# A change to a kernel

A Trainium2 kernel in Tile. Each change is traced through the code before it is run; then its result is given, and at the end why.

## The inputs

From the reference program:

~~~python
D_MODEL = 1024
BATCH = 1
SEQ = 2048
DEPTH = 1
N_MIXERS = 2
MLSTM_HEADS = 4
MLSTM_DK = 128
MLSTM_DV = D_MODEL // MLSTM_HEADS
MLSTM_CHUNK = 128
QK_WIDTH = MLSTM_HEADS * MLSTM_DK
V_WIDTH = MLSTM_HEADS * MLSTM_DV
N_GATE_COLS = 4 * MLSTM_HEADS
MLSTM_IN_WIDTH = 2 * QK_WIDTH + 2 * V_WIDTH + N_GATE_COLS
FORGET_BIAS = 3.0
POOL_WINDOWS = (2, 4, 8, 16)
POOL_GROUPS = len(POOL_WINDOWS)
POOL_GROUP_WIDTH = D_MODEL // POOL_GROUPS
D_FF = 4 * D_MODEL
PLE_DIM = 256
N_MLSTM_LAYERS = (DEPTH + N_MIXERS - 1) // N_MIXERS
N_POOL_LAYERS = DEPTH // N_MIXERS
EPS = 1e-6
kernel_name = 'hybrid_mlstm_pool_encoder'
_drawn_inputs = setup_inputs
def setup_inputs(seed: int = 0) -> dict:
    key = jax.random.key(seed)
    ks = jax.random.split(key, 24)
    def nrm(k, shape, fan_in):
        return jax.random.normal(k, shape, jnp.float32) * (fan_in ** -0.5)
    def gain(k, shape):
        return 1.0 + 0.05 * jax.random.normal(k, shape, jnp.float32)
    nA, nB = N_MLSTM_LAYERS, N_POOL_LAYERS
    gate_base = jnp.array([0.0, FORGET_BIAS, 0.0, FORGET_BIAS], jnp.float32)[None, :, None]
    return {
        'x': jax.random.normal(ks[0], (BATCH, SEQ, D_MODEL), jnp.float32),
        'p': jax.random.normal(ks[1], (DEPTH, BATCH, SEQ, PLE_DIM), jnp.float32),
        'norm_mix': gain(ks[2], (DEPTH, D_MODEL)),
        'norm_mlp': gain(ks[3], (DEPTH, D_MODEL)),
        'norm_ple': gain(ks[4], (DEPTH, D_MODEL)),
        'norm_final': gain(ks[5], (D_MODEL,)),
        'mlstm_w_in': nrm(ks[6], (nA, D_MODEL, MLSTM_IN_WIDTH), D_MODEL),
        'mlstm_b_gates': gate_base + 0.1 * jax.random.normal(ks[7], (nA, 4, MLSTM_HEADS), jnp.float32),
        'mlstm_head_norm': gain(ks[8], (nA, V_WIDTH)),
        'mlstm_w_out': nrm(ks[9], (nA, V_WIDTH, D_MODEL), V_WIDTH),
        'pool_w_in': nrm(ks[10], (nB, D_MODEL, D_MODEL), D_MODEL),
        'pool_w_grp': nrm(ks[11], (nB, POOL_GROUPS, POOL_GROUP_WIDTH, POOL_GROUP_WIDTH), POOL_GROUP_WIDTH),
        'pool_scale': gain(ks[12], (nB, D_MODEL)),
        'pool_w_out': nrm(ks[13], (nB, D_MODEL, D_MODEL), D_MODEL),
        'mlp_w1': nrm(ks[14], (DEPTH, D_MODEL, D_FF), D_MODEL),
        'mlp_w2': nrm(ks[15], (DEPTH, D_FF, D_MODEL), D_FF),
        'ple_w': nrm(ks[16], (DEPTH, PLE_DIM, D_MODEL), PLE_DIM),
        'ple_gate_w': nrm(ks[17], (DEPTH, D_MODEL, D_MODEL), D_MODEL),
        'ple_gate_b': 0.02 * jax.random.normal(ks[18], (DEPTH, D_MODEL), jnp.float32),
    }
def setup_inputs(seed=0):
    import zlib
    import numpy as np
    out = dict(_drawn_inputs(seed))
    spreads = {}
    factors = {'norm_ple': 23.113, 'ple_gate_b': 57.812}
    for name, (base, spread) in spreads.items():
        noise = np.random.default_rng([zlib.crc32(name.encode()), seed]).standard_normal(out[name].shape)
        drawn = base * np.exp(spread * noise) if base else spread * noise
        out[name] = __import__('jax').numpy.asarray(drawn.astype(out[name].dtype))
    for name, factor in factors.items():
        out[name] = (out[name] * factor).astype(out[name].dtype)
    return out
~~~

## The kernel

This version passes the check below. Parts that the changes do not touch are left out, as marked.

~~~python
from contextlib import ExitStack
import concourse.bass as bass
import concourse.tile as tile
from concourse import mybir
from concourse.masks import make_identity
from concourse._compat import with_exitstack
F32 = mybir.dt.float32
F32R = mybir.dt.float32r
AF = mybir.ActivationFunctionType
ALU = mybir.AluOpType
AX = mybir.AxisListType
PSUM = bass.MemoryType.PSUM
DRAM = bass.MemoryType.DRAM
P = 128
S = 2048
D = 1024
KD = D // P
NC = S // P
H = 4
# ... lines 20 to 25 stand in the diff
NH = 46
NEG = -1.0e30
QC, KC, VC, OC, GC = 0, 512, 1024, 2048, 3072
@with_exitstack
def hybrid_mlstm_kernel(
    ctx: ExitStack,
    tc: tile.TileContext,
    x: bass.AP,
# ... lines 34 to 48 left out
):
    nc = tc.nc
    x, p, out = x[0], p[0, 0], out[0]
    w_in, w_out, w1, w2, ple_w, gate_w = (w[0] for w in (w_in, w_out, w1, w2, ple_w, gate_w))
    const = ctx.enter_context(tc.tile_pool(name="const", bufs=1))
    dram = ctx.enter_context(tc.tile_pool(name="dram", bufs=1, space=DRAM))
    psm = ctx.enter_context(tc.tile_pool(name="psm", bufs=1, space=PSUM))
    sb = ctx.enter_context(tc.tile_pool(name="sb", bufs=1))
    def ps_mm(name):
        return psm.tile([P, 512], F32, tag="mm", bufs=4, name=name)
    def ps_tr(name):
        return psm.tile([P, 512], F32, tag="tr", bufs=3, name=name)
    def ps_s(name):
        return psm.tile([P, 512], F32, tag="s", bufs=1, name=name)
    def Ht(name, shape, dt=F32):
# ... lines 64 to 84 stand in the diff
    in_d = dram.tile([NC, 2, H, P], F32, name="in_d")
    dc_d = dram.tile([P], F32, name="dc_d")
# ... lines 87 to 97 stand in the diff
    def rstd(ss, n):
# ... lines 99 to 106 stand in the diff
        V.tensor_tensor(y, y, t, op=ALU.mult)
        return y
    def small(nm, bufs=3):
        return sb.tile([P, 8], F32, tag=nm, bufs=bufs, name=nm)
    def mm3(ps, lh, ll, rh, rl, first, last):
        TE.matmul(ps, lh, rh, start=first, stop=False)
        TE.matmul(ps, lh, rl, start=False, stop=False)
        TE.matmul(ps, ll, rh, start=False, stop=last)
    class Weight:
        def __init__(self, src, shape):
            self.src, self.shape = src, shape
        def dma(self):
            self.st = Ht("wst", self.shape)
            SP.dma_start(self.st, self.src)
        def prep(self):
            self.hi = Ht("whi", self.shape, F32R)
            self.lo = Ht("wlo", self.shape, F32R)
            split(self.hi, self.lo, self.st)
            self.st = None
    def cols_w(w, c0, n=P):
        return Weight(w[:, c0:c0 + n].rearrange("(k p) n -> p k n", p=P), [P, KD, n])
    def rows_w(w, r0):
        return Weight(w[r0:r0 + P, :], [P, D])
# ... lines 130 to 154 stand in the diff
                for j in range(4):
                    t = Ht("raw", [P, D])
                    SP.dma_start(t, self.load(j))
                    self.raw.append(t)
        def norm(self):
            ss = small("ss")
            self.xs = []
            for j in range(4):
                xs = Ht("xs", [P, D])
                A.activation(xs, self.raw[j], AF.Square, scale=1.0 / 32.0, accum_out=ss[:, j:j + 1])
                self.xs.append(xs)
            r = rstd(ss[:, :4], 4)
            for j in range(4):
                V.tensor_scalar_mul(self.xs[j], self.raw[j], r[:, j:j + 1])
        def tr(self, k):
            pt = ps_tr("pt")
            for j in range(4):
                TE.transpose(pt[:, j * P:(j + 1) * P], self.xs[j][:, k * P:(k + 1) * P], ident)
            t = Ht("xT", [P, 2, 512], F32R)
# ... lines 174 to 190 stand in the diff
            if gsb[blk] is None:
                gsb[blk] = Ht("gsb", [P, 1024])
# ... lines 193 to 199 stand in the diff
    def feat_group(w, pr, evac, c0):
# ... lines 201 to 207 stand in the diff
        def f(ps, c0):
            t = St("ev", [P, 4, P])
            pv = ps.rearrange("p (c t) -> p c t", t=P)
            if qk == 0:
                A.activation(t, pv, AF.Copy, scale=DK ** -0.5)
            else:
                V.tensor_copy(t, pv)
            SP.dma_start(kq_d[c0:c0 + 4, :, qk, h, :].rearrange("c p t -> p c t"), t)
        return f
# ... lines 217 to 223 stand in the diff
    def slab_job(prs, blk, col, evac):
        w = cols_w(w_in, col)
        return Job([feat_group(w, prs[s], evac, blk * 8 + s * 4) for s in range(2)], [w])
    def v_job(prs, blk, half):
        ws = [Weight(
            w_in[kk * 256:(kk + 1) * 256, VC + half * 512:VC + (half + 1) * 512].rearrange("(k p) n -> p k n", p=P),
            [P, 2, 512]) for kk in range(4)]
        def group(tt):
            def f():
                ps = ps_mm("psv")
                pr = prs[tt // 4]
# ... lines 235 to 250 stand in the diff
    def gate_prep():
        for blk in range(2):
            SP.dma_start(g_d[:, blk * 1024:(blk + 1) * 1024], gsb[blk][0:32])
        ga = Ht("ga", [P, 8, P])
        gb_ = Ht("gb", [P, 8, P])
        z = lambda i: (ga if i < 8 else gb_)[:, i % 8, :]
        sm = sb.tile([P, 16], F32, tag="gsm", name="sm")
        bi, bf = sm[:, 0:1], sm[:, 1:2]
        for d in range(2):
            for gi in range(2):
# ... lines 261 to 263 left out
                for hl in range(2):
                    r0 = hl * 16 + (2 * d + gi) * 4
                    SP.dma_start(
                        z(gi * 2 + hl)[64 * d:64 * d + 64, :],
                        g_d[r0:r0 + 4, :].rearrange("h (c t) -> (h c) t", t=P))
        I, F = z(4), z(5)
        V.scalar_tensor_tensor(I, z(0), bi, z(1), op0=ALU.add, op1=ALU.add)
# ... lines 271 to 279 stand in the diff
        V.tensor_tensor(ln, ln, dn, op=ALU.subtract)
        lf = z(8)
        V.scalar_tensor_tensor(lf, F, 0.0, ln, op0=ALU.min, op1=ALU.subtract)
        def dirs(ap):
            return ap[0:64], ap[64:128, ::-1]
        b, g = z(9), z(10)
        for o_, l_, n_ in zip(dirs(b), dirs(lf), dirs(ones)):
            V.tensor_tensor_scan(o_, n_, l_, 0.0, op0=ALU.mult, op1=ALU.add)
        V.tensor_tensor(g, I, b, op=ALU.subtract)
        gmax = sm[:, 2:3]
        V.tensor_reduce(gmax, g, axis=AX.X, op=ALU.max)
# ... lines 291 to 303 left out
        m0 = sm[:, 3:4]
        SP.dma_start(m0[0:64], rec[0:4, 2, 0:NC])
        SP.dma_start(m0[64:128], rec[32:36, 2, 1:NC + 1])
        ml, nml = sm[:, 4:5], sm[:, 5:6]
        V.tensor_tensor(ml, m0, gmax, op=ALU.max)
        V.tensor_scalar_mul(nml, ml, -1.0)
        M, nM = z(11), z(12)
        for (o_, g_, i_) in zip(dirs(M), dirs(g), (m0[0:64], m0[64:128])):
# ... lines 312 to 329 stand in the diff
        for j, dst in enumerate((gcol, wcol, ecol)):
# ... lines 331 to 377 stand in the diff
            c = self.c
            self.kq = Ht("kq", [P, 2, H, P])
            SP.dma_start(self.kq, kq_d[c])
            self.mb = Ht("mb", [P, 2, H, P])
# ... lines 382 to 391 stand in the diff
            SP.dma_start(self.og, og_d[c])
            self.xt = Ht("xt", [P, D])
            SP.dma_start(self.xt, x[c * P:(c + 1) * P, :])
        def scores(self):
            c = self.c
            self.pS = ps_s("pS")
# ... lines 398 to 430 stand in the diff
            for d in range(2):
                den = nt[d][:, :, DV]
                r = rd[:, d * H:(d + 1) * H]
                V.scalar_tensor_tensor(r, den, -1.0, den, op0=ALU.mult, op1=ALU.max)
                V.tensor_tensor(r, r, cols(ecol, d, c), op=ALU.max)
            V.reciprocal(rd, rd)
            ss = small("ssh")
            jk = Ht("jk", [P, H, DV])
            for h in range(H):
                a, b = nt[0][:, h, 0:DV], nt[1][:, h, 0:DV]
# ... lines 441 to 448 stand in the diff
            hf = self.hr.rearrange("p h v -> p (h v)")
            self.hi = Ht("hThi", [P, KD, P], F32R)
            self.lo = Ht("hTlo", [P, KD, P], F32R)
            for g4 in range(2):
                pt = ps_tr("pth")
                for j in range(4):
                    k = g4 * 4 + j
# ... lines 456 to 462 stand in the diff
            for k in range(KD):
                mm3(ps, self.hi[:, k], self.lo[:, k], wo[k].hi[:, sl], wo[k].lo[:, sl], k == 0, k == KD - 1)
            V.tensor_tensor(self.xt[:, sl], ps, self.xt[:, sl], op=ALU.add)
            if n == 1:
                SP.dma_start(h1_d[self.c], self.xt)
    NF = DFF // P
    FB = 2
    class Mlp:
        def __init__(self, blk):
            self.blk = blk
            self.acc = [None] * 8
            self.preps = [Prep(None, gains["mlp"], raws=[]) for _ in range(2)]
        def load(self, sub):
            for j in range(sub * 4, sub * 4 + 4):
                a = Ht("acc", [P, D])
                SP.dma_start(a, h1_d[self.blk * 8 + j])
                self.acc[j] = a
# ... lines 480 to 489 stand in the diff
                t = Ht("hd", [P, 2, 512], F32R)
                split(t[:, 0], t[:, 1], r)
                hd[sub] = t
            return f
        def g2(self, ws, hds, tt, n):
            def f():
                ps = ps_mm("ps2")
                sl = slice(n * 512, (n + 1) * 512)
                tk = slice((tt % 4) * P, (tt % 4 + 1) * P)
                for i, w in enumerate(ws):
                    hd = hds[i][tt // 4]
                    mm3(ps, hd[:, 0, tk], hd[:, 1, tk], w.hi[:, sl], w.lo[:, sl], i == 0, i == len(ws) - 1)
                a = self.acc[tt]
                V.tensor_tensor(a[:, sl], a[:, sl], ps, op=ALU.add)
            return f
        def store(self, tt):
            def f():
                SP.dma_start(h2_d[tt], self.acc[tt])
            return f
        def jobs(self):
            js = []
            for fb in range(NF // FB):
# ... lines 512 to 515 left out
                g = []
                for tt in range(8):
                    for n in range(2):
                        g.append(self.g2(w2s, hds, tt, n))
                    if fb == NF // FB - 1 and self.blk == 0:
                        g.append(self.store(tt))
                js.append(Job(g, w2s))
# ... lines 523 to 529 stand in the diff
        def dma(self):
            if self.h2 is None:
                self.h2 = Ht("h2", [P, D])
                SP.dma_start(self.h2, h2_d[self.t])
            self.p = St("p", [P, PLE])
            SP.dma_start(self.p, p[self.t * P:(self.t + 1) * P, :])
        def square(self, ss):
            self.xs = Ht("xs", [P, D])
            A.activation(self.xs, self.h2, AF.Square, scale=1.0 / 32.0, accum_out=ss)
        def scale(self, r):
            V.scalar_tensor_tensor(self.xs, self.h2, r, rowc["ple"], op0=ALU.mult, op1=ALU.mult)
        def transposes(self):
            self.hi = Ht("eThi", [P, KD, P], F32R)
            self.lo = Ht("eTlo", [P, KD, P], F32R)
            for g4 in range(2):
                pt = ps_tr("pte")
                for j in range(4):
                    k = g4 * 4 + j
                    TE.transpose(pt[:, j * P:(j + 1) * P], self.xs[:, k * P:(k + 1) * P], ident)
                ks = slice(g4 * 4, g4 * 4 + 4)
                split(self.hi[:, ks], self.lo[:, ks], pt.rearrange("p (k t) -> p k t", t=P))
            self.pT = St("pT", [P, 2, 2, P], F32R)
            pt = ps_tr("ptp")
            for j in range(2):
                TE.transpose(pt[:, j * P:(j + 1) * P], self.p[:, j * P:(j + 1) * P], ident)
            split(self.pT[:, 0], self.pT[:, 1], pt[:, 0:256].rearrange("p (k t) -> p k t", t=P))
        def half(self, n):
            if n == 0:
                self.g = Ht("g", [P, D])
            sl = slice(n * 512, (n + 1) * 512)
            pg = ps_mm("pg")
            for k in range(KD):
                mm3(pg, self.hi[:, k], self.lo[:, k], wgt[k].hi[:, sl], wgt[k].lo[:, sl], k == 0, k == KD - 1)
            pl = ps_mm("pl")
            for k in range(2):
# ... lines 565 to 571 stand in the diff
            self.y = Ht("y", [P, D])
            A.activation(self.y, self.g, AF.Square, scale=1.0 / 32.0, accum_out=ss)
        def fin(self, r):
            V.scalar_tensor_tensor(self.y, self.g, r, rowc["nf"], op0=ALU.mult, op1=ALU.mult)
            SP.dma_start(out[self.t * P:(self.t + 1) * P, :], self.y)
    pa = {b: [Prep(lambda j, b=b, s=s: x[(b * 8 + s * 4 + j) * P:(b * 8 + s * 4 + j + 1) * P, :], gains["mix"])
              for s in range(2)] for b in range(2)}
    jobs = {}
    seq = []
    for b in (1, 0):
        jobs[b, "v"] = [v_job(pa[b], b, half) for half in range(2)]
        jobs[b, "k"] = [slab_job(pa[b], b, KC + h * P, kq_evac(0, h)) for h in range(H)]
# ... lines 584 to 598 stand in the diff
        gates(pa[0][0], 0, 0), gates(pa[0][1], 0, 1), gate_prep] + (u0g := list(u0.groups))[4:]
    bw = []
    for c in range(NC - 1, 0, -1):
# ... lines 602 to 620 stand in the diff
            G.memset(m, 0.0)
            sgn = 1 if d == 0 else -1
            G.affine_select(out=m, in_=m, pattern=[[sgn, P]], compare_op=ALU.is_ge,
                            fill=NEG, base=0, channel_multiplier=-sgn)
            masks.append(m)
    mk_masks()
# ... lines 627 to 692 stand in the diff
            a.square(ss[:, 0:1])
        if b is not None:
            b.fin_square(ss[:, 1:2])
        lo = 0 if a is not None else 1
        hi = 2 if b is not None else 1
        r = rstd(ss[:, lo:hi], hi - lo)
        if a is not None:
# ... lines 700 to 708 stand in the diff
        if t + 1 < NC:
            toks[t + 1].transposes()
        a = toks[t + 2] if t + 2 < NC else None
        b = toks[t - 1] if t > 0 else None
        toks[t].half(0)
        if a or b:
            pair_norms(a, b)
# ... lines 716 to 719 left out
def kernel(**inputs):
# ... lines 721 to 725 left out
    for name in _INS:
        a = _np.ascontiguousarray(inputs[name])
        arrays[f"in_{name}"] = a
        args.append(nc.dram_tensor(f"in_{name}", a.shape, mybir.dt.from_np(a.dtype), kind="ExternalInput").ap())
# ... lines 730 to 734 left out
~~~

## The check

Each version is built for the chip and then run in the instruction-level simulator with its race detector on. The run must end, and the outputs must be finite and agree with the reference within bounds. A version can fail by a data race, a semaphore race, a deadlock, NaN or inf, wrong values, a read of memory that it has not written, or a refusal by the build. The simulator fills memory that was never written with NaN and refuses most reads of bytes that still belong to an earlier tile. Tile gives a tile its slot at its first write; tiles of one tag take their slots in the order in which the code first writes them, while other ready work may be reordered; a deadlock over slots is found when the kernel is built. The race detector takes semaphore waits and drains, with what follows from them, as order. Queue order serves between TensorE's matmuls and transposes, except in the row-tile case below; on another engine it does not order a compute instruction's write after an earlier compute instruction's read, whatever the distance. It also counts as data races, when nothing orders them, two engines on one PSUM bank and 32-partition quadrant, reads included; two matmuls from different row tiles of one tiling mode into one bank and quadrant; and two Pool instructions in which different Q7 cores both read or both write the same 16 partitions, the cores being counted from each operand's start partition. A wait on an engine's compute instruction covers its earlier compute instructions. Most reads of SBUF or PSUM bytes last written under another tensor's name are refused, padding included.

## Change 1, to the kernel above

~~~diff
--- before.py
+++ after.py
@@ -20,6 +20,7 @@
 DK = 128
 DV = 256
 DVE = DV + 1
+DVX = DV + 2
 DFF = 4096
 PLE = 256
 EPS = 1e-6
@@ -64,21 +65,49 @@
         return sb.tile(shape, dt, tag="H", bufs=NH, name=name)
     def St(name, shape, dt=F32):
         return sb.tile(shape, dt, tag="S", bufs=5, name=name)
-    V, A, G, TE, SP = nc.vector, nc.scalar, nc.gpsimd, nc.tensor, nc.sync
-    A.preload_act_table_set("natural_log_exp_and_others")
+    class Engine:
+        def __init__(self, engine):
+            self.engine, self.last, self.strict = engine, None, False
+        def __getattr__(self, name):
+            f = getattr(self.engine, name)
+            def call(*a, **kw):
+                if self.strict and self.last is not None:
+                    with tc.issue_after(self.last.ins):
+                        r = f(*a, **kw)
+                else:
+                    r = f(*a, **kw)
+                self.last = r
+                return r
+            return call
+    def strict(*engines):
+        for e in (V, A, TE):
+            e.strict = e in engines
+    V, A, G, TE, SP = Engine(nc.vector), Engine(nc.scalar), nc.gpsimd, Engine(nc.tensor), nc.sync
+    rowc = {}
+    table = {"set": None, "last": None}
+    def in_order(f):
+        if table["last"] is None:
+            table["last"] = f()
+        else:
+            with tc.issue_after(table["last"].ins):
+                table["last"] = f()
+    def act(o_, i_, func, **kw):
+        name = "sigmoid" if func == AF.Sigmoid else "exp_ln"
+        if name == "exp_ln" and table["set"] != name:
+            in_order(lambda: A.preload_act_table_set("natural_log_exp_and_others"))
+        table["set"] = name
+        in_order(lambda: A.activation(o_, i_, func, **kw))
     ident = const.tile([P, P], F32, name="ident")
     make_identity(nc, ident)
     ones = const.tile([P, P], F32, name="ones")
     G.memset(ones, 1.0)
-    gains = {}
-    for nm, g in (("mix", norm_mix[0]), ("mlp", norm_mlp[0]), ("hn", head_norm[0])):
-        t = const.tile([P, KD], F32, name=f"g_{nm}")
-        SP.dma_start(t, g.rearrange("(k p) -> p k", p=P))
-        gains[nm] = t
+    gains = {nm: const.tile([P, KD], F32, name=f"g_{nm}") for nm in ("mix", "mlp", "hn")}
+    def gain_load(nm, g):
+        SP.dma_start(gains[nm], g.rearrange("(k p) -> p k", p=P))
     kq_d = dram.tile([NC, P, 2, H, P], F32, name="kq_d")
-    v_d = dram.tile([NC, P, H, DVE], F32, name="v_d")
+    v_d = dram.tile([NC, P, 2, H, DVX], F32R, name="v_d")
     og_d = dram.tile([NC, P, KD, P], F32, name="og_d")
-    cb_d = dram.tile([NC, P, H, DVE], F32, name="cb_d")
+    cb_d = dram.tile([NC, P, 2, H, DVX], F32R, name="cb_d")
     h1_d = dram.tile([NC, P, D], F32, name="h1_d")
     h2_d = dram.tile([NC // 2, P, D], F32, name="h2_d")
     nm_d = dram.tile([NC, 2, H, P], F32, name="nm_d")
@@ -87,11 +116,11 @@
     def weave(main, side):
         n, done = len(main), 0
         for i, f in enumerate(main):
-            f()
-            upto = (i + 1) * len(side) // n
+            upto = -(-(i + 1) * len(side) // n)
             for g in side[done:upto]:
                 g()
             done = upto
+            f()
     def split(hi, lo, src, eng=None):
         A.copy(hi, src)
         (eng or V).tensor_tensor(lo, src, hi.bitcast(F32), op=ALU.subtract)
@@ -99,8 +128,8 @@
         T = lambda nm: sb.tile([P, 8], F32, tag=nm, bufs=3, name=nm)[:, :n]
         a, y, t = T("rsa"), T("rsy"), T("rst")
         V.tensor_scalar_add(a, ss, EPS)
-        A.activation(y, a, AF.Ln)
-        A.activation(y, y, AF.Exp, scale=-0.5)
+        act(y, a, AF.Ln)
+        act(y, y, AF.Exp, scale=-0.5)
         V.tensor_tensor(t, a, y, op=ALU.mult)
         V.tensor_tensor(t, t, y, op=ALU.mult)
         V.tensor_scalar(t, t, -0.5, 1.5, op0=ALU.mult, op1=ALU.add)
@@ -130,25 +159,34 @@
     class Job:
         def __init__(self, groups, weights=(), side=()):
             self.groups, self.weights, self.side = groups, list(weights), list(side)
+            self.ready = False
+            self.slots = [[], []]
     def run(jobs):
         def dma(i):
             if i < len(jobs):
                 for w in jobs[i].weights:
                     w.dma()
         for i, j in enumerate(jobs):
-            if i == 0:
+            if i == 0 and j.ready:
+                dma(1)
+            elif i == 0:
                 dma(0)
                 for w in j.weights:
                     w.prep()
                 dma(1)
             dma(i + 2)
             nxt = [w.prep for w in jobs[i + 1].weights] if i + 1 < len(jobs) else []
-            weave(j.groups, list(j.side) + nxt)
+            if j.slots[0] or j.slots[1]:
+                n = len(j.groups) // 2
+                for f in j.slots[0] + nxt + j.groups[:n] + j.slots[1] + j.groups[n:]:
+                    f()
+            else:
+                weave(j.groups, nxt + j.side)
     class Prep:
         def __init__(self, load, gain, raws=None):
             self.load, self.gain = load, gain
             self.raw = raws
-            self.xT = [None] * KD
+            self.hi, self.lo, self.pair = [None] * KD, [None] * KD, []
         def dma(self):
             if self.raw is None:
                 self.raw = []
@@ -174,17 +212,53 @@
             g = self.gain[:, k:k + 1]
             A.activation(t[:, 0], pt, AF.Copy, scale=g)
             V.scalar_tensor_tensor(t[:, 1], pt, g, t[:, 0].bitcast(F32), op0=ALU.mult, op1=ALU.subtract)
-            self.xT[k] = t
+            self.hi[k], self.lo[k] = t[:, 0], t[:, 1]
+        def dma1(self, j):
+            self.raw = self.raw or []
+            t = Ht("raw", [P, D])
+            SP.dma_start(t, self.load(j))
+            self.raw.append(t)
+        def norm1(self, j):
+            ss = small("ss1")
+            xs = Ht("xs", [P, D])
+            A.activation(xs, self.raw[j], AF.Square, scale=1.0 / 32.0, accum_out=ss[:, 0:1])
+            r = rstd(ss[:, :1], 1)
+            V.scalar_tensor_tensor(xs, self.raw[j], r[:, 0:1], rowc["mix"], op0=ALU.mult, op1=ALU.mult)
+            self.xs1 = xs
+        def tr1(self, j):
+            pts = []
+            if self.hi[0] is None:
+                for k in range(0, KD, 2):
+                    hl = [Ht("xT", [P, 2, 512], F32R) for _ in range(2)]
+                    for i in range(2):
+                        self.hi[k + i], self.lo[k + i] = hl[0][:, i], hl[1][:, i]
+                    self.pair.append(hl)
+            for g4 in range(2):
+                pt = ps_tr("pt")
+                for i in range(4):
+                    k = g4 * 4 + i
+                    TE.transpose(pt[:, i * P:(i + 1) * P], self.xs1[:, k * P:(k + 1) * P], ident)
+                pts.append(pt)
+            sl = slice(j * P, (j + 1) * P)
+            for i in range(2):
+                for g4 in range(2):
+                    hi, lo = self.pair[g4 * 2 + i]
+                    A.copy(hi[:, :, sl], pts[g4][:, i * 256:(i + 1) * 256].rearrange("p (k t) -> p k t", t=P))
+                for g4 in range(2):
+                    hi, lo = self.pair[g4 * 2 + i]
+                    V.tensor_tensor(lo[:, :, sl], pts[g4][:, i * 256:(i + 1) * 256].rearrange("p (k t) -> p k t", t=P),
+                                    hi[:, :, sl].bitcast(F32), op=ALU.subtract)
         def steps(self):
             return [self.dma, self.norm] + [lambda k=k: self.tr(k) for k in range(KD)]
     gcol = const.tile([P, P], F32, name="gcol")
     wcol = const.tile([P, P], F32, name="wcol")
     ecol = const.tile([P, P], F32, name="ecol")
     dcb = const.tile([P, P], F32, name="dcb")
-    wg0 = Ht("wg0", [P, KD, 16])
-    wg = Ht("wg", [P, KD, 32], F32R)
-    SP.dma_start(wg0, w_in[:, GC:GC + 16].rearrange("(k p) n -> p k n", p=P))
-    split(wg[:, :, 0:16], wg[:, :, 16:32], wg0)
+    wg = const.tile([P, KD, 32], F32R, name="wg")
+    def wg_load():
+        wg0 = St("wg0", [P, KD, 16])
+        SP.dma_start(wg0, w_in[:, GC:GC + 16].rearrange("(k p) n -> p k n", p=P))
+        split(wg[:, :, 0:16], wg[:, :, 16:32], wg0)
     gsb = [None, None]
     def gates(pr, blk, sub):
         def f():
@@ -193,7 +267,7 @@
             ps = ps_mm("psg")
             for k in range(KD):
                 for hl in range(2):
-                    TE.matmul(ps[:32], wg[:, k, :], pr.xT[k][:, hl, :],
+                    TE.matmul(ps[:32], wg[:, k, :], (pr.hi, pr.lo)[hl][k],
                               start=(k == 0 and hl == 0), stop=(k == KD - 1 and hl == 1))
             V.tensor_copy(gsb[blk][0:32, sub * 512:(sub + 1) * 512], ps[:32])
         return f
@@ -201,7 +275,7 @@
         def f():
             ps = ps_mm("psf")
             for k in range(KD):
-                mm3(ps, w.hi[:, k], w.lo[:, k], pr.xT[k][:, 0], pr.xT[k][:, 1], k == 0, k == KD - 1)
+                mm3(ps, w.hi[:, k], w.lo[:, k], pr.hi[k], pr.lo[k], k == 0, k == KD - 1)
             evac(ps, c0)
         return f
     def kq_evac(qk, h):
@@ -217,7 +291,7 @@
     def o_evac(j):
         def f(ps, c0):
             t = St("ev", [P, 4, P])
-            A.activation(t, ps.rearrange("p (c t) -> p c t", t=P), AF.Sigmoid)
+            act(t, ps.rearrange("p (c t) -> p c t", t=P), AF.Sigmoid)
             V.tensor_scalar_mul(t, t, gains["hn"][:, j:j + 1])
             SP.dma_start(og_d[c0:c0 + 4, :, j, :].rearrange("c p t -> p c t"), t)
         return f
@@ -235,16 +309,13 @@
                 sl = slice((tt % 4) * P, (tt % 4 + 1) * P)
                 for k in range(KD):
                     w = ws[k // 2]
-                    mm3(ps, pr.xT[k][:, 0, sl], pr.xT[k][:, 1, sl], w.hi[:, k % 2], w.lo[:, k % 2],
+                    mm3(ps, pr.hi[k][:, sl], pr.lo[k][:, sl], w.hi[:, k % 2], w.lo[:, k % 2],
                         k == 0, k == KD - 1)
-                t = St("vev", [P, 2, DVE])
-                G.memset(t[:, :, DV:DVE], 1.0)
-                pv = ps.rearrange("p (h v) -> p h v", h=2)
-                if tt % 2:
-                    A.copy(t[:, :, 0:DV], pv)
-                else:
-                    V.tensor_copy(t[:, :, 0:DV], pv)
-                SP.dma_start(v_d[blk * 8 + tt, :, half * 2:half * 2 + 2, :], t)
+                t = Ht("vev", [P, 2, 2, DVX], F32R)
+                G.memset(t[:, :, :, DV:DVX].bitcast(F32), 0.0)
+                G.memset(t[:, 0, :, DV:DV + 1].bitcast(F32), 1.0)
+                split(t[:, 0, :, 0:DV], t[:, 1, :, 0:DV], ps.rearrange("p (h v) -> p h v", h=2))
+                SP.dma_start(v_d[blk * 8 + tt, :, :, half * 2:half * 2 + 2, :].bitcast(F32), t.bitcast(F32))
             return f
         return Job([group(tt) for tt in range(8)], ws)
     g_d = dram.tile([32, S], F32, name="g_d")
@@ -271,9 +342,9 @@
         V.scalar_tensor_tensor(F, z(2), bf, z(3), op0=ALU.add, op1=ALU.add)
         na, e, u, ln, dn, ru = z(0), z(1), z(2), z(3), z(6), z(7)
         V.scalar_tensor_tensor(na, F, -1.0, F, op0=ALU.mult, op1=ALU.min)
-        A.activation(e, na, AF.Exp)
+        act(e, na, AF.Exp)
         V.tensor_scalar_add(u, e, 1.0)
-        A.activation(ln, u, AF.Ln)
+        act(ln, u, AF.Ln)
         V.scalar_tensor_tensor(dn, u, -1.0, e, op0=ALU.add, op1=ALU.subtract)
         V.reciprocal(ru, u)
         V.tensor_tensor(dn, dn, ru, op=ALU.mult)
@@ -312,18 +383,18 @@
             V.tensor_tensor_scan(o_, g_, g_, i_, op0=ALU.max, op1=ALU.max)
         V.tensor_scalar_mul(nM, M, -1.0)
         it, em, w = z(13), z(14), z(15)
-        A.activation(it, nM, AF.Exp, bias=m0)
+        act(it, nM, AF.Exp, bias=m0)
         for d in range(2):
             prt = slice(64 * d, 64 * d + 64)
             SP.dma_start(nm_d[:, d].rearrange("c h t -> h c t"), nM[prt])
             SP.dma_start(in_d[:, d].rearrange("c h t -> h c t"), it[prt])
         dec = sm[:, 6:7]
-        A.activation(dec, m0, AF.Exp, bias=nml)
+        act(dec, m0, AF.Exp, bias=nml)
         SP.dma_start(dc_d.unsqueeze(1), dec)
         SP.dma_start(dcb, dc_d.partition_broadcast(P))
         V.tensor_tensor(em, b, M, op=ALU.add)
-        A.activation(em, em, AF.Exp, scale=-1.0)
-        A.activation(w, g, AF.Exp, bias=nml)
+        act(em, em, AF.Exp, scale=-1.0)
+        act(w, g, AF.Exp, bias=nml)
         pt = ps_tr("ptg")
         for j, srct in enumerate((g, w, em)):
             TE.transpose(pt[:, j * P:(j + 1) * P], srct, ident)
@@ -331,47 +402,59 @@
             V.tensor_copy(dst, pt[:, j * P:(j + 1) * P])
     def cols(t, d, c):
         return t.rearrange("p (d h c) -> p d h c", d=2, h=H)[:, d, :, c]
-    def wk_of(kt, d, c):
+    def k_transposed(kt):
         pk = ps_tr("pk")
         for h in range(H):
             TE.transpose(pk[:, h * P:(h + 1) * P], kt[:, h, :], ident)
-        wk = St("wk", [P, H, P])
+        return pk
+    def wk_of(pk, d, c):
+        m = St("wkm", [P, H, P])
         V.tensor_tensor(
-            wk, pk.rearrange("p (h d) -> p h d", h=H),
+            m, pk.rearrange("p (h d) -> p h d", h=H),
             cols(wcol, d, c).unsqueeze(2).broadcast_to([P, H, P]), op=ALU.mult)
+        wk = Ht("wk", [P, 2, H, P], F32R)
+        split(wk[:, 0], wk[:, 1], m)
         return wk
+    def load_pair(src, names):
+        r = []
+        for hl in range(2):
+            t = Ht(names[hl], [P, H, DVX], F32R)
+            G.dma_start(t, src[:, hl])
+            r.append(t)
+        return r
     def state_update(C, wk, vx, d, c):
-        Cn = Ht("Cn", [P, H, DVE])
+        Cn = Ht("Cn", [P, H, DVX])
         for h in range(H):
-            pu = ps_mm("pu")
-            TE.matmul(pu[:, :DVE], wk[:, h, :], vx[:, h, :], start=True, stop=True)
+            pu = ps_mm("pu")[:, :DVX]
+            mm3(pu, wk[:, 0, h], wk[:, 1, h], vx[0][:, h], vx[1][:, h], True, True)
             i = d * 64 + h * NC + c
-            V.scalar_tensor_tensor(
-                Cn[:, h, :], C[:, h, :], dcb[:, i:i + 1], pu[:, :DVE], op0=ALU.mult, op1=ALU.add)
+            if C is None:
+                V.tensor_copy(Cn[:, h, :], pu)
+            else:
+                V.scalar_tensor_tensor(Cn[:, h, :], C[:, h, :], dcb[:, i:i + 1], pu, op0=ALU.mult, op1=ALU.add)
         return Cn
+    def state_split(C):
+        r = [Ht("Chi", [P, H, DVX], F32R), Ht("Clo", [P, H, DVX], F32R)]
+        split(r[0], r[1], C)
+        return r
     cbw = {}
     def bwd_steps(c):
         s = {}
         def load():
             s["kt"] = Ht("kt", [P, H, P])
             SP.dma_start(s["kt"], kq_d[c, :, 0])
-            s["vx"] = Ht("vx", [P, H, DVE])
-            SP.dma_start(s["vx"], v_d[c])
+            s["vx"] = load_pair(v_d[c], ("vh", "vl"))
         def one():
-            if c == NC - 1:
-                cbw["C"] = Ht("Cb", [P, H, DVE])
-                V.memset(cbw["C"], 0.0)
-            SP.dma_start(cb_d[c], cbw["C"])
-            s["wk"] = wk_of(s["kt"], 1, c)
+            s["wk"] = wk_of(k_transposed(s["kt"]), 1, c)
         def two():
-            cbw["C"] = state_update(cbw["C"], s["wk"], s["vx"], 1, c)
-            if c == 1:
-                SP.dma_start(cb_d[0], cbw["C"])
+            cbw["C"] = state_update(cbw.get("C"), s["wk"], s["vx"], 1, c)
+            for hl, t in enumerate(state_split(cbw["C"])):
+                SP.dma_start(cb_d[c - 1, :, hl].bitcast(F32), t.bitcast(F32))
         return [load, one, two]
     masks = []
     wo = [rows_w(w_out, k * P) for k in range(KD)]
     class Chunk:
-        Cf = None
+        Cf = Cs = None
         def __init__(self, c):
             self.c = c
         def dma(self):
@@ -382,10 +465,10 @@
             SP.dma_start(self.mb, nm_d[c].partition_broadcast(P))
             self.ib = Ht("ib", [P, 2, H, P])
             SP.dma_start(self.ib, in_d[c].partition_broadcast(P))
-            self.vx = Ht("vx", [P, H, DVE])
-            SP.dma_start(self.vx, v_d[c])
-            self.cb = Ht("cb", [P, H, DVE])
-            SP.dma_start(self.cb, cb_d[c])
+        def dma1(self):
+            c = self.c
+            self.vx = load_pair(v_d[c], ("vh", "vl"))
+            self.cb = load_pair(cb_d[c], ("cbh", "cbl")) if c < NC - 1 else None
         def dma2(self):
             c = self.c
             self.og = Ht("og", [P, KD, P])
@@ -398,33 +481,50 @@
             for h in range(H):
                 TE.matmul(self.pS[:, h * P:(h + 1) * P], self.kq[:, 0, h], self.kq[:, 1, h], start=True, stop=True)
             if c < NC - 1:
-                self.wk = wk_of(self.kq[:, 0], 0, c)
-        def weights(self):
+                self.pk = k_transposed(self.kq[:, 0])
+        def pre(self):
             c = self.c
             for d in range(2):
                 G.tensor_tensor(self.mb[:, d], self.mb[:, d],
                                 masks[d].unsqueeze(1).broadcast_to([P, H, P]), op=ALU.add)
                 G.tensor_tensor(self.ib[:, d], self.kq[:, 1], self.ib[:, d], op=ALU.mult)
+        def exps(self):
+            c = self.c
             for d in range(2):
                 for h in range(H):
                     i = d * 64 + h * NC + c
-                    A.activation(self.mb[:, d, h], self.mb[:, d, h], AF.Exp, bias=gcol[:, i:i + 1])
+                    act(self.mb[:, d, h], self.mb[:, d, h], AF.Exp, bias=gcol[:, i:i + 1])
+        def weights(self):
+            self.pT = [Ht("pTh", [P, 2, H, P], F32R), Ht("pTl", [P, 2, H, P], F32R)]
+            self.qs = [Ht("qsh", [P, 2, H, P], F32R), Ht("qsl", [P, 2, H, P], F32R)]
+            A.copy(self.qs[0], self.ib)
+            for d in range(2):
                 V.tensor_tensor(self.mb[:, d], self.pS.rearrange("p (h t) -> p h t", h=H), self.mb[:, d], op=ALU.mult)
+                A.copy(self.pT[0][:, d], self.mb[:, d])
+            for d in range(2):
+                V.tensor_tensor(self.pT[1][:, d], self.mb[:, d], self.pT[0][:, d].bitcast(F32), op=ALU.subtract)
+            G.tensor_tensor(self.qs[1], self.ib, self.qs[0].bitcast(F32), op=ALU.subtract)
             self.nt = [None, None]
+        def wk_split(self):
+            if self.c < NC - 1:
+                self.wk = wk_of(self.pk, 0, self.c)
         def nums(self, d):
-            if Chunk.Cf is None:
-                Chunk.Cf = Ht("Cf", [P, H, DVE])
-                V.memset(Chunk.Cf, 0.0)
-            Cst = Chunk.Cf if d == 0 else self.cb
+            C = Chunk.Cs if d == 0 else self.cb
             self.nt[d] = Ht("nt", [P, H, DVE])
             for h in range(H):
-                pn = ps_mm("pn")
-                TE.matmul(pn[:, :DVE], self.mb[:, d, h], self.vx[:, h], start=True, stop=False)
-                TE.matmul(pn[:, :DVE], self.ib[:, d, h], Cst[:, h], start=False, stop=True)
+                pn = ps_mm("pn")[:, :DVX]
+                mm3(pn, self.pT[0][:, d, h], self.pT[1][:, d, h], self.vx[0][:, h], self.vx[1][:, h], True, C is None)
+                if C is not None:
+                    mm3(pn, self.qs[0][:, d, h], self.qs[1][:, d, h], C[0][:, h], C[1][:, h], False, True)
                 A.copy(self.nt[d][:, h], pn[:, :DVE])
         def state(self):
             if self.c < NC - 1:
                 Chunk.Cf = state_update(Chunk.Cf, self.wk, self.vx, 0, self.c)
+                Chunk.Cs = [Ht("Chi", [P, H, DVX], F32R), Ht("Clo", [P, H, DVX], F32R)]
+                A.copy(Chunk.Cs[0], Chunk.Cf)
+        def state_lo(self):
+            if self.c < NC - 1:
+                V.tensor_tensor(Chunk.Cs[1], Chunk.Cf, Chunk.Cs[0].bitcast(F32), op=ALU.subtract)
         def norm(self):
             c, nt = self.c, self.nt
             rd = small("rd")
@@ -441,8 +541,10 @@
                 V.tensor_scalar_mul(a, a, rd[:, h:h + 1])
                 V.scalar_tensor_tensor(a, b, rd[:, H + h:H + h + 1], a, op0=ALU.mult, op1=ALU.add)
                 A.activation(jk[:, h], a, AF.Square, scale=1.0 / 16.0, accum_out=ss[:, h:h + 1])
-            rh = rstd(ss[:, :H], H)
-            self.hr = jk
+            self.ss, self.hr = ss, jk
+        def norm_end(self):
+            rh = rstd(self.ss[:, :H], H)
+            jk, nt = self.hr, self.nt
             for h in range(H):
                 V.tensor_scalar_mul(jk[:, h], nt[0][:, h, 0:DV], rh[:, h:h + 1])
         def transposes(self):
@@ -456,7 +558,7 @@
                     TE.transpose(pt[:, j * P:(j + 1) * P], hf[:, k * P:(k + 1) * P], ident)
                 ks = slice(g4 * 4, g4 * 4 + 4)
                 V.tensor_tensor(self.og[:, ks], pt.rearrange("p (k t) -> p k t", t=P), self.og[:, ks], op=ALU.mult)
-                split(self.hi[:, ks], self.lo[:, ks], self.og[:, ks])
+                split(self.hi[:, ks], self.lo[:, ks], self.og[:, ks], V)
         def out(self, n):
             ps = ps_mm("pso")
             sl = slice(n * 512, (n + 1) * 512)
@@ -480,10 +582,10 @@
                 self.preps[sub].raw.append(a)
         def g1(self, w, sub, hd):
             def f():
-                xT = self.preps[sub].xT
+                pr = self.preps[sub]
                 ps = ps_mm("ps1")
                 for k in range(KD):
-                    mm3(ps, w.hi[:, k], w.lo[:, k], xT[k][:, 0], xT[k][:, 1], k == 0, k == KD - 1)
+                    mm3(ps, w.hi[:, k], w.lo[:, k], pr.hi[k], pr.lo[k], k == 0, k == KD - 1)
                 r = St("r", [P, 512])
                 A.activation(r, ps, AF.Relu)
                 V.tensor_tensor(r, r, r, op=ALU.mult)
@@ -523,7 +625,6 @@
             return js
     wgt = [rows_w(gate_w, k * P) for k in range(KD)]
     wpl = [rows_w(ple_w, k * P) for k in range(2)]
-    rowc = {}
     class Tok:
         def __init__(self, t, h2=None):
             self.t, self.h2 = t, h2
@@ -565,7 +666,7 @@
                 mm3(pl, self.pT[:, 0, k], self.pT[:, 1, k], wpl[k].hi[:, sl], wpl[k].lo[:, sl], k == 0, k == 1)
             g = self.g[:, sl]
             V.tensor_tensor(g, pg, rowc["gb"][:, sl], op=ALU.add)
-            A.activation(g, g, AF.Sigmoid)
+            act(g, g, AF.Sigmoid)
             V.tensor_tensor(g, pl, g, op=ALU.mult)
             V.tensor_tensor(g, g, self.h2[:, sl], op=ALU.add)
         def fin_square(self, ss):
@@ -584,15 +685,47 @@
         jobs[b, "q"] = [slab_job(pa[b], b, QC + h * P, kq_evac(1, h)) for h in range(H)]
         jobs[b, "o"] = [slab_job(pa[b], b, OC + j * P, o_evac(j)) for j in range(KD)]
         seq += jobs[b, "v"] + jobs[b, "k"] + jobs[b, "q"] + jobs[b, "o"]
-    for st in pa[1][0].steps():
-        st()
+    strict(V, A, TE)
     v0 = jobs[1, "v"][0]
-    v0.groups = [lambda: weave(v0g[:4], pa[1][1].steps())] + [
-        gates(pa[1][0], 1, 0), gates(pa[1][1], 1, 1)] + (v0g := list(v0.groups))[4:]
+    v0.ready = True
+    p0 = pa[1][0]
+    p0.dma1(0)
+    rowc["mix"] = Ht("row_mix", [P, D])
+    SP.dma_start(rowc["mix"], norm_mix[0].partition_broadcast(P))
+    for j in range(4):
+        v0.weights[j].dma()
+        if j < 3:
+            p0.dma1(j + 1)
+    p0.norm1(0)
+    for w in v0.weights[:2]:
+        w.prep()
+    p0.tr1(0)
+    for w in v0.weights[2:]:
+        w.prep()
+    p0.norm1(1)
+    v0g = list(v0.groups)
+    v0g[0]()
+    p0.tr1(1)
+    pa[1][1].dma()
+    p0.norm1(2)
+    v0g[1]()
+    wg_load()
+    gain_load("mix", norm_mix[0])
+    gain_load("hn", head_norm[0])
+    gain_load("mlp", norm_mlp[0])
+    p0.tr1(2)
+    p0.norm1(3)
+    v0g[2]()
+    p0.tr1(3)
+    strict()
+    v0.groups = [lambda: weave(v0g[3:4], pa[1][1].steps()[1:]), gates(pa[1][0], 1, 0)] + v0g[4:] + [
+        gates(pa[1][1], 1, 1)]
     s0 = pa[0][0].steps()
     o = jobs[1, "o"]
     o[5].side += s0[:1]
     o[6].side += s0[1:2]
+    o[6].groups, o[7].groups = [o[6].groups[0], o[7].groups[0]], [o[6].groups[1], o[7].groups[1]]
+    o[6].weights, o[7].weights = o[6].weights + o[7].weights, []
     o[7].side += s0[2:]
     u0 = jobs[0, "v"][0]
     u0.groups = [lambda: weave(u0g[:4], pa[0][1].steps())] + [
@@ -602,19 +735,16 @@
         bw.append(bwd_steps(c))
     steps = [bw[0][0]]
     for i, s in enumerate(bw):
-        if i + 1 < len(bw):
-            nl = bw[i + 1][0]
-            steps.append(lambda s=s, nl=nl: (s[1](), nl(), s[2]()))
-        else:
-            steps.append(lambda s=s: (s[1](), s[2]()))
-    jobs[0, "v"][1].side += steps[:5]
-    for i in range(3):
-        jobs[0, "k"][i].side += steps[5 + i:6 + i]
-    for i in range(4):
-        jobs[0, "q"][i].side += steps[8 + i:9 + i]
+        nl = bw[i + 1][0] if i + 1 < len(bw) else (lambda: None)
+        steps += [s[1], lambda s=s, nl=nl: (nl(), s[2]())]
     o = jobs[0, "o"]
-    for i in range(4):
-        o[i].side += steps[12 + i:13 + i]
+    jobs[0, "v"][1].side += steps[:9]
+    at = 9
+    for j in jobs[0, "k"][:3] + jobs[0, "q"] + o[:4]:
+        j.slots[0].append(steps[at])
+        j.slots[1].append(steps[at + 1])
+        at += 2
+    assert at == len(steps)
     def mk_masks():
         for d in range(2):
             m = const.tile([P, P], F32, name=f"mask{d}")
@@ -627,66 +757,70 @@
     ch = [Chunk(c) for c in range(NC)]
     for i in range(4):
         a, b = wo[2 * i], wo[2 * i + 1]
-        o[3 + i].side += [a.dma, b.dma]
-        o[4 + i].side += [a.prep, b.prep]
-    o[6].side += [ch[0].dma]
-    o[7].side += [ch[0].scores, ch[0].weights]
+        o[2 + i].slots[1] += [a.dma, b.dma]
+        o[3 + i].slots[1] += [a.prep, b.prep]
+    o[6].groups, o[7].groups = [o[6].groups[0], o[7].groups[0]], [o[6].groups[1], o[7].groups[1]]
+    o[6].weights, o[7].weights = o[6].weights + o[7].weights, []
+    o[4].slots[1] += [ch[0].dma, ch[0].pre]
+    o[5].slots[1] += [ch[0].exps, ch[0].scores, ch[0].dma1]
+    o[6].slots[0] += [ch[0].wk_split, ch[0].weights]
+    o[6].slots[1] += [ch[1].dma, ch[1].pre, lambda: ch[0].nums(0), ch[0].state]
+    o[7].slots[0] += [ch[0].dma2, lambda: ch[0].nums(1), ch[0].state_lo, ch[1].exps, ch[1].scores, ch[1].wk_split, ch[1].dma1, ch[0].norm]
+    o[7].slots[1] += [ch[1].weights, ch[0].norm_end, ch[2].dma, ch[2].pre]
     run(seq)
     ml = [Mlp(b) for b in range(2)]
-    for c in range(NC + 1):
-        if c == 0:
-            ch[1].dma()
+    for c in range(1, NC):
+        n = c < NC - 1
+        if c == 1:
+            ch[0].transposes()
+        ch[c].dma2()
+        ch[c].nums(0)
+        ch[c].state()
+        ch[c].state_lo()
+        ch[c].nums(1)
+        if n:
+            ch[c + 1].scores()
+            ch[c + 1].wk_split()
+            ch[c + 1].dma1()
+            ch[c + 1].exps()
+            ch[c + 1].weights()
+        else:
+            ml[0].load(0)
+        if c == 1:
+            ch[0].out(0)
+        elif c > 2:
+            ch[c - 2].out(0)
+        ch[c].norm()
         if c + 2 < NC:
             ch[c + 2].dma()
-        if c < NC:
-            ch[c].dma2()
-            ch[c].nums(0)
-            ch[c].state()
-        if c == NC - 1:
-            ml[0].load(0)
-        if c == NC:
-            ml[0].preps[0].norm()
-        if c > 0:
+            ch[c + 2].pre()
+        if c > 1:
             ch[c - 1].transposes()
-        if c < NC:
-            ch[c].nums(1)
-        if c + 1 < NC:
-            ch[c + 1].scores()
-        if c < NC:
-            if c + 1 < NC:
-                ch[c + 1].weights()
-            if c > 0:
-                ch[c - 1].out(0)
-            ch[c].norm()
-            if c > 0:
-                ch[c - 1].out(1)
-        else:
-            for k in range(KD):
-                ml[0].preps[0].tr(k)
-            ch[c - 1].out(0)
-            ch[c - 1].out(1)
+        ch[c].norm_end()
+        if c > 1:
+            ch[c - 2].out(1)
+    ml[0].preps[0].norm()
+    ml[0].load(1)
+    ch[NC - 2].out(0)
+    ch[NC - 1].transposes()
+    ch[NC - 2].out(1)
+    for k in range(KD):
+        ml[0].preps[0].tr(k)
+    ch[NC - 1].out(0)
+    ch[NC - 1].out(1)
     m0, m1 = ml[0].jobs(), ml[1].jobs()
-    m0[0].groups = [lambda: weave(m0g[:FB], [lambda: ml[0].load(1)] + ml[0].preps[1].steps()[1:])] + \
+    m0[0].groups = [lambda: weave(m0g[:FB], ml[0].preps[1].steps()[1:])] + \
         (m0g := list(m0[0].groups))[FB:]
-    m1[0].groups = [lambda: weave(m1g[:FB], [lambda: ml[1].load(1)] + ml[1].preps[1].steps()[1:])] + \
+    m1[0].groups = [lambda: weave(m1g[:FB], ml[1].preps[1].steps()[2:])] + \
         (m1g := list(m1[0].groups))[FB:]
-    m0[-1].side += [lambda: ml[1].load(0)] + ml[1].preps[0].steps()[1:]
+    m0[-2].side += [lambda: ml[1].load(0)]
+    m0[-1].side += ml[1].preps[0].steps()[1:6] + [lambda: ml[1].load(1)] + \
+        ml[1].preps[0].steps()[6:] + [ml[1].preps[1].norm]
     toks = [Tok(t) for t in range(NC)]
     def row_consts():
         for nm, src in (("ple", norm_ple[0]), ("gb", gate_b[0]), ("nf", norm_final)):
             rowc[nm] = Ht(f"row_{nm}", [P, D])
             SP.dma_start(rowc[nm], src.partition_broadcast(P))
-    ws = wgt + wpl
-    side = [ws[0].dma, ws[1].dma]
-    for i, w in enumerate(ws):
-        side.append(w.prep)
-        if i + 2 < len(ws):
-            side.append(ws[i + 2].dma)
-    side += [row_consts, toks[0].dma, toks[1].dma]
-    m1[-1].side += side
-    run(m0 + m1)
-    for t in range(8):
-        toks[8 + t].h2 = ml[1].acc[t]
     def pair_norms(a, b):
         ss = small("sse")
         if a is not None:
@@ -700,9 +834,17 @@
             a.scale(r[:, 0:1])
         if b is not None:
             b.fin(r[:, hi - lo - 1:hi - lo])
-    pair_norms(toks[0], None)
-    pair_norms(toks[1], None)
-    toks[0].transposes()
+    ws = wgt + wpl
+    side = [row_consts, toks[0].dma, toks[1].dma, ws[0].dma, ws[1].dma,
+            lambda: pair_norms(toks[0], None), lambda: pair_norms(toks[1], None), toks[0].transposes]
+    for i, w in enumerate(ws):
+        side.append(w.prep)
+        if i + 2 < len(ws):
+            side.append(ws[i + 2].dma)
+    m1[-1].side += side
+    run(m0 + m1)
+    for t in range(8):
+        toks[8 + t].h2 = ml[1].acc[t]
     for t in range(NC):
         if t + 2 < NC:
             toks[t + 2].dma()
~~~

### Trace

1. The diff, in order:
- DVX=258 is added. The `Engine` wrapper, `strict` and `act` add `issue_after` edges. Gains load late.
- `v_d` and `cb_d` become F32R hi/lo pairs. `weave` runs its side work first.
- `run` gains `ready` and `slots`. Prep gains `dma1`, `norm1`, `tr1` and split `hi`/`lo` lists. `wg` moves to const.
- `vev` moves from tag S to tag H. `wk` becomes an F32R pair tile in H, with `wkm` in S. `load_pair` loads through G.
- The state is split into `Chi`/`Clo`. Chunk is cut into `pre`, `exps`, `weights`, `wk_split`, `nums`, `state`, `state_lo` and `norm_end`.
- The last two o jobs of each block are regrouped. The bwd steps, wo loads and first chunks go into `slots`. The chunk loop, Mlp sides and token prologue are reordered.

2. Does space still fit? The largest H tile is 4·258·4 = 4128 bytes, and 46 of them make 189888. S is 5·2048 = 10240. Const holds ident, ones, gains, four columns, `wg` and two masks, 5216 in all. Eight small tags take 768 and `gsm` 64. The sum is 206176 against about 212,800, which leaves about 6,600 for the omitted lines. PSUM is 4+3+1 = 8 banks, unchanged.

3. Are the prologue reads written first? `p0.tr1(0)` creates four pairs, 8 H tiles, and fills columns 0:128. `v0g[0]` reads columns 0:128 only. `v0g[3]` runs after `tr1(3)`. `wg_load()` precedes both `gates`, and `gain_load("mix")` precedes `pa[1][1]`'s `tr`. Pair index g4*2+i holds k = 4·g4+2i and the next, which matches `pts[g4][:, i*256:(i+1)*256]`. This closes.

4. Dtypes: stores bitcast both sides to F32 on SP. Loads into F32R go through `G.dma_start`. The Trainium skill's DMA page says that a float32r destination always casts and that casts belong to GpSimd, so the issuing engine is right. `vev` columns 256 and 257 get 0.0 and then 1.0 in hi column 256, so all 258 are written. No PSUM operand is on G.

5. States: for c=15, `cbw.get("C")` is None and `Cn` is a copy. `cb_d[14..0]` is written, and chunks 14..0 read it. In `nums`, C None gives start and stop in one `mm3`; otherwise the second `mm3` continues the group. Values hold.

6. The step count is 1+2·15 = 31. Nine go to v[1] and 11 jobs take two each, so the assert holds. Load of c=7 is in step 16, q[0]'s second slot, after k[3] wrote `kq_d`. This closes.

7. H slots early on. Job v0 of block 1: v0 hi/lo 8, xT 8, raw 4, xs 4, next weights about 6; then xT 16 with the raws gone, about 34. Block 0's v[0]: xT 8, hi/lo 8, 6 of next weights, xs 4, xT 8, gsb, vev, about 36. v[1]: 27 plus about 9 of bwd. All are below 46.

8. H slots in block 0's o jobs. In o[4]: xT 16, w4 and w5 hi/lo 4, w6 and w7 staged 2, wo 8 hi/lo plus 2 staged, ch0 `kq`, `mb`, `ib` 3, total 35. In o[5]: xT 16, w5 2, w6 and w7 4, wo 12+2, ch0 3, `dma1` 4, total 43. Both fit.

9. o[6] runs `j.slots[0] + nxt + j.groups[:n] + j.slots[1] + j.groups[n:]` with groups [o6 s0, o7 s0] and n = 1. After `scores`, `kq` of ch0 is dead. `wk_split` adds `wk`; `weights` adds `pTh`, `pTl`, `qsh`, `qsl` and ends `mb` and `ib`. Live: xT 16, w6 and w7 4, wo 14, vh/vl/cbh/cbl 4, wk 1, pT and qs 4 = 43.

10. Slots[1] of o[6] begins with `a.prep, b.prep` for wo 6 and 7, added before the chunk calls. The first prep reaches 45 and falls to 44. The second reaches 46 and falls to 45. Now wo is 16 tiles. Next comes `ch[1].dma`: `kq` takes slot 46, `mb` is the 47th and `ib` the 48th.

11. Can something later in the code free a slot without these? The tiles held are:
- pa[0][0]'s 8 xT, read by o7 s0, and pa[0][1]'s 8, read in o[7];
- w6 and w7, read by the same groups;
- wo, read by `out`;
- ch0's vh, vl and pT, read by `nums(0)` and `nums(1)`, qs and cb by `nums(1)`, and wk by `state`;
- ch1's `kq`, whose `ib` product needs `ib`, itself waiting.

The only early relief would be o7 s0, which stands after slots[1] and could be reordered.

12. What does o7 s0 need? `ps = ps_mm("psf")`, tag mm, 4 bufs. Before it in the code, `ch[0].nums(0)` writes four `pn` tiles and `state` four `pu` tiles of that tag, so `psf` is the ninth after o6 s0's. Each `pn` is released by `A.copy(self.nt[d][:, h], pn[:, :DVE])`. The first such copy is the first write of `nt`, an H tile that comes after ch1's `mb` and `ib` in H order. `mb` has no slot, so `nt` has none; the four `pn` fill the four banks; `pu` and `psf` wait.

13. Does any other release break this? `state` would free `wk`, but its `pu` needs a bank. `nums(1)` comes later in mm order too. pa[0][1] and the w tiles need `psf` tiles. The chain is mb → H slot → xT read by o7 s0 → mm bank → copy of pn → nt → H order behind mb. It is a cycle.

14. Is the count sound within its margin? It exceeds 46 by two at `ib`, so one miscounted tile would not remove it. wo is live to the chunk loop (`wo[k].hi[:, sl]`), cb exists for c=0 since 0 < 15, and each xT is 4096 bytes, one slot. Tiles of the omitted gate lines could only add.

15. Remaining places, briefly. pS has one buffer and `scores(c+1)` follows `weights(c)`. `pk` holds one of three tr banks. The `act` edges follow code order. No race appears, since Tile orders these accesses.

16. Weighing: values and operands hold, but H slots and mm banks wait on each other in o[6] on every schedule that keeps tag order. The forecast is a slot deadlock found when the kernel is built.

Verdict before the run: it deadlocks (chance of passing: 14 in 100).

### Result

The version deadlocked.

~~~text
DeadlockException: Deadlock detected!
Tile pu_4477 (needed by I-4478, InstMatmult from kernel.py::78) is waiting for a slot of tag 'mm' of pool 'psm' (bufs=4); all of that tag's slots are held by pn_4456, pn_4461, pn_4466, pn_4471.
Tile mb_4447 (needed by I-4448, InstDMACopy from kernel.py::465) is waiting for a slot of tag 'H' of pool 'sb' (bufs=46); all of that tag's slots are held by cbh_4358, cbl_4360, kq_4445, pTh_4396, pTl_4397, qsh_4398, qsl_4399, vh_4354, vl_4356, whi_4157, whi_4161, whi_4235, whi_4239, whi_4286, whi_4290, whi_4323, whi_4327, whi_4437, whi_4441, wk_4393, wlo_4158, wlo_4162, wlo_4236, wlo_4240, wlo_4287, wlo_4291, wlo_4324, wlo_4328, wlo_4438, wlo_4442, xT_1950, xT_1958, xT_1995, xT_2003, xT_2011, xT_2019, xT_2027, xT_2035, xT_2110, xT_2149, xT_2157, xT_2196, xT_2204, xT_2212, xT_2251, xT_2259.
If the tiles on a line above must be live at the same time, raise bufs= for their tag or give some of them another tag.
  line 873, in kernel: with tile.TileContext(nc) as tc:
~~~

## Trying a fix

Steps 10 to 13 found it. The message stops one tile sooner than step 10: `kq_4445` is the 46th holder and `mb_4447` waits in H, while `pn_4456`, `pn_4461`, `pn_4466` and `pn_4471` hold all four mm banks against `pu_4477`.

~~~diff
--- before.py
+++ after.py
@@ -765,5 +765,5 @@
     o[5].slots[1] += [ch[0].exps, ch[0].scores, ch[0].dma1]
     o[6].slots[0] += [ch[0].wk_split, ch[0].weights]
-    o[6].slots[1] += [ch[1].dma, ch[1].pre, lambda: ch[0].nums(0), ch[0].state]
+    o[7].slots[0] += [ch[1].dma, ch[1].pre, lambda: ch[0].nums(0), ch[0].state]
     o[7].slots[0] += [ch[0].dma2, lambda: ch[0].nums(1), ch[0].state_lo, ch[1].exps, ch[1].scores, ch[1].wk_split, ch[1].dma1, ch[0].norm]
     o[7].slots[1] += [ch[1].weights, ch[0].norm_end, ch[2].dma, ch[2].pre]
~~~

The four calls now follow o7 s0, whose matmuls free eight xT: 45 falls to 37. `ch[1].dma` gives 40, and `nums(1)` peaks at 45. Later `ch[1].weights` reaches about 44, and `ch[2].dma` the same, within 46. The steady chunk loop peaks near 43, the token prologue at about 45. Order among the calls stays, so operands hold. The remaining risk is a race or wrong values that the deadlock hid; a pass looks likely. Chance of passing: 77 in 100.

The patched version passed the check.

The run confirms that H and mm no longer wait on each other; it does not test the forecast's peaks, and nothing was run on a chip. The patch cures the fault for the check, giving up `nums(0)`, `state` and ch1's loads ahead of o7 s0. Moving `nums(0)` and `state` alone could do too, untested. "One tile sooner than step 10" is false: step 10 itself makes `mb` the 47th.

## Why change 1 failed

The rule, from the text of the check: a tile gets its slot at its first write, and tiles of one tag are first written in code order. A group that would free slots of one tag, but itself needs a tile of another tag, therefore cannot pass an earlier tile of that other tag that still waits for its slot. Before the change, `nums` and `state` first ran in the chunk loop, after `run(seq)`, so no `pn` or `pu` of a chunk stood ahead of an o group's `psf`.

On a chip. The build stops while the instructions are being ordered, so no program exists and nothing reaches a chip.

The trace in hindsight. The forecast of a slot deadlock was right. Steps 9 to 13 decided it, and they hold against the message. Steps 7 and 8 are hand counts, step 7 only approximate; the message stands at a later place, which shows that ordering got past those. Step 2's space sum leaves out the omitted lines' tiles. Steps 5 and 15, on states and races, were not tested by the first run, which stopped in ordering; the patched version's pass supports their conclusions, and step 4's on dtypes, for the simulator.

To carry over. When work is interleaved into a job whose later group still holds many slots, count the tag at each new tile, then check whether the group that frees slots needs a second tag whose releases wait on tiles queued behind the blocked one.
